# A change to a kernel

A Trainium2 kernel in raw Bass. Each change is traced through the code before it is run; then its result is given, and at the end why.

## The inputs

From the reference program:

~~~python
D_MODEL = 1024
BATCH = 1
SEQ = 256
DEPTH = 2
N_A_LAYERS = DEPTH // 2
N_B_LAYERS = DEPTH - N_A_LAYERS
CHUNK = 128
A_EXPAND = 2
A_WIDTH = A_EXPAND * D_MODEL
A_GROUPS = 16
A_GROUP_DIM = A_WIDTH // A_GROUPS
HEAD_DIM = 64
N_Q_HEADS = D_MODEL // HEAD_DIM
N_KV_HEADS = max(1, N_Q_HEADS // 8)
Q_PER_KV = N_Q_HEADS // N_KV_HEADS
B_WIDTH = N_Q_HEADS * HEAD_DIM
KV_WIDTH = N_KV_HEADS * HEAD_DIM
WINDOW = 128
ROPE_THETA = 10000.0
EPS = 1e-5
N_MIXERS = 2
N_RET_LAYERS = (DEPTH + 1) // 2
N_MLA_LAYERS = DEPTH // 2
DN_ALPHA = (2.0 * DEPTH) ** 0.25
DN_BETA = (8.0 * DEPTH) ** -0.25
LN_EPS = 1e-5
ROPE_BASE = 10000.0
RET_HEADS = 4
RET_DK = D_MODEL // RET_HEADS
RET_DV = 2 * RET_DK
RET_HK = RET_HEADS * RET_DK
RET_HV = RET_HEADS * RET_DV
RET_IN = 2 * RET_HK + 2 * RET_HV
RET_CHUNK = 128
MLA_HEADS = 8
MLA_NOPE = 128
MLA_ROPE = 64
MLA_VDIM = 128
MLA_Q_RANK = 384
MLA_KV_RANK = 256
MLA_IN = MLA_Q_RANK + MLA_KV_RANK + MLA_ROPE
MLA_QBLOCK = 128
PEER_HEADS = 8
def setup_inputs(seed=0):
    out = dict(first_inputs(seed))
    for name, value in second_inputs(seed + 1).items():
        if name != "x":
            out[name + "_2"] = value
    return out
def setup_inputs(seed=0):
    import zlib
    import numpy as np
    out = dict(_drawn_inputs(seed))
    spreads = {}
    factors = {'a_norm_g': 5.345,
     'a_ln_g': 8.0,
     'a_ln_b': 8.0,
     'a_bs': 8.0,
     'kv_norm_g': 8.0,
     'b_kv': 4.573,
     'b_norm_g': 8.0,
     'b_bq': 8.0,
     'b_sinks': 3.894,
     'ret_gn_g_2': 8.0,
     'ret_gn_b_2': 8.0,
     'mla_q_norm_2': 8.0,
     'mla_kv_norm_2': 8.0,
     'peer_u_2': 2.94}
    for name, (base, spread) in spreads.items():
        noise = np.random.default_rng([zlib.crc32(name.encode()), seed]).standard_normal(out[name].shape)
        drawn = base * np.exp(spread * noise) if base else spread * noise
        out[name] = __import__('jax').numpy.asarray(drawn.astype(out[name].dtype))
    for name, factor in factors.items():
        out[name] = (out[name] * factor).astype(out[name].dtype)
    return out
~~~

## The kernel

This version passes the check below. Parts that the changes do not touch are left out, as marked.

~~~python
from contextlib import ExitStack
import numpy as np
import concourse.bass as bass
from concourse import mybir
P = 128
T = 256
NB = T // P
D = 1024
DC = D // P
W_A = 2048
RING = 2
SPLIT = 4
GATED = 28
GROUPS = T // 4
EPS = 1e-5
ALPHA = 4.0 ** 0.25
HEADS_B, KVH, DH = 16, 2, 64
RET_H, RET_DK, RET_DV = 4, 256, 512
MLA_H, Q_RANK, KV_RANK, ROPE = 8, 384, 256, 64
PK_H, NKEYS, TOPK = 8, 128, 16
# ... lines 21 to 31 left out
PV_AFTER = {"b": [1, 3, 7, 11], "m": [1, 3, 5, 7]}
# ... lines 33 to 47 left out
X_STAGES = [
# ... lines 49 to 56 left out
def first_index(stages):
    at, out = 0, {}
# ... lines 59 to 62 left out
SLAB0, N_SLABS = first_index(SLAB_STAGES)
X0, _ = first_index(X_STAGES)
# ... lines 65 to 75 stand in the diff
COLS = [("a_g", 8), ("kv_g", 8), ("b_g", 8), ("gn_g", 16), ("gn_b", 16), ("m_qg", 3), ("m_kvg", 2), ("invf", 1)]
ROWS = [("ln_g", 2048), ("ln_b", 2048), ("bs", 2048), ("bq", 1024), ("bkv", 256), ("sinks", 16),
# ... lines 78 to 82 left out
def build(nc, h_kept, slabs, x_in, cols_in, rows_in, ws_in, keys_in, pos_row, pos_col, rope_in, diff_in, out):
# ... lines 84 to 87 left out
    with ctx:
        def sb(name, shape, dt=f32):
            return ctx.enter_context(nc.sbuf_tensor(name, shape, dt))
        made = {}
        def sem(name):
            if name not in made:
                made[name] = ctx.enter_context(nc.semaphore(name))
            return made[name]
# ... lines 96 to 100 left out
        big = sb("big", [P, NKEYS * T])
# ... lines 102 to 104 left out
        hT_hi = sb("hT_hi", [P, DC, T], f32r)
        hT_lo = sb("hT_lo", [P, DC, T], f32r)
# ... lines 107 to 113 left out
        rope_row = sb("rope_row", [P, NB, 2, 32])
        st = sb("st", [P, 8, 6])
        mv = sb("mv", [P, 8, 2])
        rstd = sb("rstd", [P, 8])
# ... lines 118 to 122 left out
        G = [ctx.enter_context(nc.psum_tensor(f"G{i}", [P, 512], f32)) for i in range(4)]
        X = [ctx.enter_context(nc.psum_tensor(f"X{i}", [P, 512], f32)) for i in range(4)]
# ... lines 125 to 134 left out
        def col(name, i):
            return cols[:, COL0[name] + i:COL0[name] + i + 1]
# ... lines 137 to 140 left out
        xs = area(0, NB, D)
        A_v = area(2048, NB, W_A)
        A_u = area(6144, 16, T)
        A_g = area(10240, 16, T)
        A_y = area(14336, 16, T)
# ... lines 146 to 148 left out
        A_yh = area_r("A_yh", 6144, 16, T)
        A_yl = area_r("A_yl", 2048, 16, T)
        hKV_hi = area_r("hKV_hi", 26624, DC, T)
        hKV_lo = area_r("hKV_lo", 17152, DC, T)
        fin_g = area(27648, D)
        lnw = area(30720, 2, D)
        ffn_w = area(8192, 2, D)
# ... lines 156 to 159 left out
        R_decay = area(32256, 8)
# ... lines 161 to 177 left out
        R_v = area(5120, NB, 2048)
        R_g = area(9216, 16, T)
        R_D = area(13312, RET_H, 512)
        R_s = area(15360, RET_H, NB, T)
        R_y = area(17408, NB, 2048)
        R_yT = area(21504, 16, T)
        R_yh = area_r("R_yh", 0, 16, T)
        R_yl = area_r("R_yl", 5120, 16, T)
        cosT, sinT = area(28928, T), area(29184, T)
        R_diff = area(26624, 2, 512)
        R_lg = area(32264, 6, 8)
# ... lines 189 to 232 left out
        half_done = sem("half_done")
        g_free = [sem(f"g_free{i}") for i in range(4)]
        x_full = sem("x_full")
        x_free = [sem(f"x_free{i}") for i in range(4)]
        dve_step, act_step, pool_step = sem("dve_step"), sem("act_step"), sem("pool_step")
        block = ctx.enter_context(nc.Block())
        def fours(eng, n):
            if n % 4 or n < 8:
                for j in range(n):
                    yield j, j
            else:
                with eng.Fori(0, n // 4) as it:
                    for j in range(4):
                        yield j, it * 4 + j
        def at(n, size):
            return bass.ds(n * size, size) if not isinstance(n, int) else slice(n * size, (n + 1) * size)
        def flat(ap):
            names = "abcd"[:len(ap.shape) - 1]
            return ap.rearrange(f"p {' '.join(names)} -> p ({' '.join(names)})")
        def x_tile(eng, stage, i):
            x = X0[stage] + i
            eng.wait_ge(x_full, x + 1)
            return X[x % 4], x_free[x % 4]
        def x_read(eng, stage, i=None):
            tiles = range(max(0, XTILES[stage] - 4), XTILES[stage]) if i is None else [i]
            for k in tiles:
                x = X0[stage] + k
                eng.wait_ge(x_free[x % 4], x // 4 + 1)
        def g_tile(eng, stage, j, n):
            s = SLAB0[stage] + j
            eng.wait_ge(half_done, n * 2 + 2 * (SLAB0[stage] + 1))
            return G[s % 4], g_free[s % 4]
# ... lines 265 to 276 left out
        R_a = area(29440, 4, 320)
# ... lines 278 to 281 left out
        def _(sp):
# ... lines 283 to 290 stand in the diff
            with sp.Fori(1, N_SLABS // RING) as it:
                for j in range(RING):
                    for half in range(2):
                        sp.wait_ge(split_ready, it * (2 * RING) + (2 * (j - RING) + half + 1))
                        load(j, half, slabs[bass.ds(it * RING + j, 1)].rearrange("a p n -> (a p) n"))
            for s in range(N_SLABS // RING * RING, N_SLABS):
# ... lines 297 to 306 stand in the diff
                if n % 4 or n < 8:
# ... lines 308 to 420 left out
            def transpose_rows(stage, src, chunks=DC, tiles=None):
                for i in range(XTILES[stage]) if tiles is None else tiles:
                    tile = x_begin(stage, i)
                    for a in range(min(2, chunks - 2 * i)):
                        for b in range(NB):
                            c = 2 * i + a
                            last = nc.tensor.transpose(tile[:, a * T + b * P:a * T + (b + 1) * P],
# ... lines 428 to 435 stand in the diff
                        last = nc.tensor.transpose(tile[:, c * P:(c + 1) * P], src[:, b, o:o + P], ident[:, :])
# ... lines 437 to 440 left out
            def attention(name, scores, transposes, values):
                for kind, k in attention_order(name):
# ... lines 443 to 445 left out
                    if kind == "v":
                        first = PV_AFTER[name][k - 1] + 1 if k else 0
# ... lines 448 to 458 left out
            hT = (hT_hi, hT_lo)
# ... lines 460 to 477 left out
            project_wide("a_out", (A_yh, A_yl), sem("a_y_ready"))
            transpose_block("b_tr", xs, "xs_b", 0)
            pe.wait_ge(sem("b_rest"), 2)
            lead_wide("b_q", hT, lambda: transpose_block("b_tr", xs, "xs_b", 1), lambda: pe.wait_ge(sem("b_rest"), 4))
# ... lines 482 to 543 left out
                tile = x_begin("r_y", i)
# ... lines 545 to 548 left out
            for n in (1, 2):
# ... lines 550 to 558 stand in the diff
                    transpose_block(f"p_tr{l}", h, f"h_mix{l}", b)
                x_read(pe, f"p_tr{l}")
# ... lines 561 to 667 left out
                        tile = x_begin("m_kv", i)
# ... lines 669 to 707 left out
        def _(act):
            def row(dst, name, loaded="rows_loaded", a=0, n=None):
                n = ROWN[name] if n is None else n
                src = rows_in[0:1, ROW0[name] + a:ROW0[name] + a + n]
                act.dma_start(dst, src.broadcast_to([P, n])).then_inc(sem(loaded), 16)
# ... lines 713 to 718 stand in the diff
            row(R_decay, "decay", "pos_loaded")
            row(R_invf, "invf_row", "pos_loaded")
            def split_half(s, half, r=0):
                j = s % 2
                act.wait_ge(slab_loaded[j][half], r * 32 + 16 * (s // 2 + 1))
                n = 2 * s + half - SPLIT
                if n >= 0:
                    act.wait_ge(half_done, r * 8 + (n + 1))
                nc.scalar.activation(w_hi[:, 2 * j + half, :], ring[j][:, half * 1024:(half + 1) * 1024],
                                     ACT.Copy).then_inc(hi_ready, 1)
            def split(s, r=0):
                for half in range(2):
                    split_half(s, half, r)
            def slabs_of(stage, first=0, count=None):
                count = SLABS[stage] if count is None else count
# ... lines 734 to 744 left out
            def only_split(stage, first=0, count=None):
                for _ in slabs_of(stage, first, count):
                    pass
# ... lines 748 to 750 left out
            def root_block(name, b):
                act.wait_ge(sem(f"var_{name}"), b + 1)
                nc.scalar.activation(rstd[:, b:b + 1], rstd[:, b:b + 1], ACT.Sqrt).then_inc(sem(f"std_{name}"), 1)
            def round_block(stage, to, b, g=None, done=None, after=None):
                for i in range(2):
                    tile, _ = x_tile(act, stage, 2 * b + i)
                    if after is not None:
                        act.wait_ge(sem(after), 2 * b + i + 1)
                    if g is None:
                        last = nc.scalar.activation(to[:, 4 * i:4 * i + 4, b * P:(b + 1) * P],
                                                    tile[:, :].rearrange("p (c t) -> p c t", c=4), ACT.Copy)
                    else:
                        for c in range(4):
# ... lines 764 to 770 stand in the diff
                if following:
                    split_half(s0, 0)
                root_block(name, 0)
                if following:
# ... lines 775 to 780 stand in the diff
                    tile, _ = x_tile(act, stage, i)
# ... lines 782 to 789 left out
            def take_T(stage, dst, tiles=(0, 2)):
                for i in tiles:
                    tile, free = x_tile(act, stage, i)
                    nc.scalar.activation(flat(dst[:, 2 * i:2 * i + 2, :]), tile[:, :], ACT.Copy).then_inc(free, 1)
            def take_cols(stage, dst, func=ACT.Copy, every=1, first=0, count=None):
                for j, n in slabs_of(stage, first, count):
# ... lines 796 to 802 stand in the diff
                for j in range(SLABS[stage]):
                    if j % 2:
                        take(j // 2, 0)
                    elif j and 1 in blocks:
# ... lines 807 to 812 stand in the diff
                for j, n in slabs_of(stage):
                    if j % every == 0:
                        tile, free = g_tile(act, stage, j, n)
                        nc.scalar.activation(dst[:, :, at(n, 256)], tile[:, :].rearrange("p (b n) -> p b n", b=NB),
                                             ACT.Copy).then_inc(free, 1)
            def attention(name, sinks, from_psum=None, round_to=None):
                for kind, k in attention_order(name):
# ... lines 820 to 834 left out
                    elif kind == "t":
                        tile, free = x_tile(act, stage, 0)
                        nc.scalar.activation(probsT[name][k], tile[:, :], ACT.Copy).then_inc(free, 1)
                    elif round_to is not None:
# ... lines 839 to 851 stand in the diff
            row(A_lnb, "ln_b")
            row(flat(A_bs), "bs")
            row(B_bq, "bq")
            row(B_bkv, "bkv")
# ... lines 856 to 879 stand in the diff
            only_split("b_kv")
# ... lines 881 to 884 left out
            nc.scalar.activation(flat(B_kTo)[64:128, :], tile[64:128, :], ACT.Copy).then_inc(free, 1)
            act.dma_start(flat(R_diff), diff_in).then_inc(sem("diff_loaded"), 16)
# ... lines 887 to 916 stand in the diff
                    nc.scalar.activation(flat(K_s[:, i // 4, 4 * (i % 4):4 * (i % 4) + 4, :]), tile[:, :],
                                         ACT.Copy).then_inc(free, 1)
# ... lines 919 to 939 left out
                def gelu_in_place(j, n):
                    tile, _ = g_tile(act, f"u{l}", j, n)
                    nc.scalar.activation(tile[:, :], tile[:, :], ACT.Gelu).then_inc(sem(f"gelu{l}"), 1)
                s0 = SLAB0[f"u{l}"] + GATED
                with act.Fori(0, 8) as it:
                    for j in range(4):
# ... lines 946 to 948 left out
                        split(s0 + j + RING, it)
# ... lines 950 to 965 stand in the diff
            round_T("m_ct", [M_cTh], ["m_qg"], 3)
# ... lines 967 to 976 left out
            for i in range(MLA_H):
                tile, free = x_tile(act, "m_kv", i)
                nc.scalar.activation(M_kn[:, i, :], tile[:, 0:T], ACT.Copy)
                nc.scalar.activation(M_v[:, :, i * P:(i + 1) * P], tile[:, T:].rearrange("p (b n) -> p b n", b=NB),
                                     ACT.Copy).then_inc(free, 1)
# ... lines 982 to 988 stand in the diff
            taken = [0]
            def link(ins):
                taken[0] += 1
                ins.then_inc(dve_step, 1)
                dve.wait_ge(dve_step, taken[0])
            V = nc.vector
            def stats(name, rows, centered, gathered=None, middle=None):
# ... lines 996 to 1012 left out
                else:
                    link(V.tensor_tensor(rstd[:, 0:n], mv[:, 0:n, 0], mv[:, 0:n, 0], ALU.mult))
                    V.scalar_tensor_tensor(rstd[:, 0:n], rstd[:, 0:n], EPS, mv[:, 0:n, 1], ALU.add,
                                           ALU.add).then_inc(sem(f"var_{name}"), 1)
                if middle is not None:
                    middle()
                dve.wait_ge(sem(f"std_{name}"), 1)
# ... lines 1020 to 1048 stand in the diff
                    dve.wait_ge(sem(rounded or f"rounded_{stage}"), 2 * b + i + 1)
                    if g is None:
                        last = V.tensor_tensor(lo[:, 4 * i:4 * i + 4, b * P:(b + 1) * P],
                                               tile[:, :].rearrange("p (c t) -> p c t", c=4),
                                               hi[:, 4 * i:4 * i + 4, b * P:(b + 1) * P], ALU.subtract)
                    else:
                        for c in range(4):
                            last = V.scalar_tensor_tensor(lo[:, 4 * i + c, b * P:(b + 1) * P], tile[:, c * P:(c + 1) * P],
                                                          col(g, 4 * i + c), hi[:, 4 * i + c, b * P:(b + 1) * P],
                                                          ALU.mult, ALU.subtract)
                    last.then_inc(sem(done) if done else free, 1)
# ... lines 1060 to 1072 left out
            def split(hi, lo, x):
                link(V.tensor_copy(hi, x))
                return V.tensor_tensor(lo, x, hi, ALU.subtract)
# ... lines 1076 to 1124 left out
            hT = (hT_hi, hT_lo)
            for b in range(NB):
                dve.wait_ge(sem(f"x_loaded{b}"), 16)
                for g in range(2):
                    last = V.bn_stats(st[:, 2 * b + g, :], h[:, b, g * 512:(g + 1) * 512])
# ... lines 1130 to 1136 stand in the diff
            dve.wait_ge(sem("pos_loaded"), 16 * 4)
            V.tensor_copy(R_a[:, 1, 0:T], pos_i[:, :])
# ... lines 1139 to 1153 left out
                            ).then_inc(sem("angles"), 1)
            dve.wait_ge(sem("decay_exp"), 1)
            V.tensor_scalar(R_lg[:, 1, :], R_lg[:, 0, :], -1.0, 1.0, ALU.mult, ALU.add).then_inc(sem("one_minus"), 1)
            dve.wait_ge(sem("one_minus"), 1)
# ... lines 1158 to 1161 left out
            dve.wait_ge(sem("decay_ln"), 1)
# ... lines 1163 to 1166 left out
                tile, free = w_tile(dve, "a_v", g, 1)
# ... lines 1168 to 1175 left out
                last = V.tensor_tensor(A_v[:, b, :], A_v[:, b, :], A_lng, ALU.mult)
            link(last)
# ... lines 1178 to 1187 stand in the diff
                y = A_y[:, 2 * i:2 * i + 2, :].rearrange("p a (b t) -> p a b t", b=NB)
                V.tensor_tensor(y, tile[:, :].rearrange("p (a b t) -> p a b t", a=2, b=NB),
                                bc(A_bs[:, 2 * i:2 * i + 2, :], 2, NB), ALU.add).then_inc(free, 1)
                x_read(dve, "a_sv", i)
                last = V.tensor_tensor(flat(A_y[:, 2 * i:2 * i + 2, :]), flat(A_y[:, 2 * i:2 * i + 2, :]),
                                       flat(A_u[:, 2 * i:2 * i + 2, :]), ALU.mult)
# ... lines 1194 to 1222 stand in the diff
            dve.wait_ge(sem("rope_loaded"), 16)
            dve.wait_ge(sem("rows_loaded"), 16 * 6)
            for i in range(4):
                g, b = i // 2, i % 2
                tile, free = w_tile(dve, "b_q", g, b)
                part = B_q[:, b, g * 512:(g + 1) * 512]
# ... lines 1229 to 1248 left out
            def b_masked(k):
                s, _ = units["b"][k]
# ... lines 1251 to 1256 left out
            def b_gated(k):
# ... lines 1258 to 1262 left out
                split(*[x[:, 4 * i:4 * i + 4, b * P:(b + 1) * P] for x in (B_yh, B_yl, B_yT)]
# ... lines 1264 to 1283 stand in the diff
                link(V.tensor_scalar(R_D[:, i, :], R_diff[:, 0, :], R_lg[:, 5, i:i + 1], None, ALU.mult))
                V.scalar_tensor_tensor(R_D[:, i, :], R_diff[:, 1, :], R_lg[:, 5, 4 + i:5 + i], R_D[:, i, :], ALU.mult,
                                       ALU.add).then_inc(sem("decay_arg"), 1)
            dve.wait_ge(sem("rotary_ready"), 1)
            for i in range(8):
                tile, free = g_tile(dve, "r_qk", i, i)
# ... lines 1290 to 1297 left out
            dve.sem_inc(sem("r_qk_ready"), 8)
            for i in range(RET_H):
                tile, free = x_tile(dve, "r_s", i)
# ... lines 1301 to 1331 stand in the diff
                    for i in range(n):
# ... lines 1333 to 1341 left out
            def experts(l):
# ... lines 1343 to 1397 left out
                def times_gelu(j, n, r):
                    s = SLAB0[f"u{l}"] + GATED + j
                    dve.wait_ge(sem(f"gelu{l}"), n + (1 - GATED))
                    V.tensor_tensor(big[:, at(n, 512)], G[s % 4][:, :], big[:, at(n, 512)], ALU.mult
                                    ).then_inc(g_free[s % 4], 1)
                    dve.wait_ge(g_free[s % 4], r + (tiles_before(s) + 1))
# ... lines 1404 to 1409 left out
                with dve.Fori(0, 8) as it:
                    for j in range(4):
                        for g in range(2):
                            hot2(g, it * 8 + (2 * j + g))
                        for g in range(2):
                            x = w0 + 2 * j + g - 2
                            dve.wait_ge(x_free[x % 4], it * 2 + (x // 4 + 1))
                        times_gelu(j, it * 4 + (GATED + j), it)
# ... lines 1418 to 1425 stand in the diff
                    V.tensor_copy(hT_hi[:, j, :], x).then_inc(sem(f"gated_hi{l}"), 1)
                    dve.wait_ge(sem(f"gated_hi{l}"), key + 1)
                    V.tensor_tensor(hT_lo[:, j, :], x, hT_hi[:, j, :], ALU.subtract).then_inc(sem(f"gated_split{l}"), 1)
                def rest_of_weights(j, it):
                    slot = (s0 + j // 2) % RING
# ... lines 1431 to 1438 stand in the diff
                        dve.wait_ge(half_done, it * 4 + (2 * s0 + j - 3))
                        gated(j, it * 4 + j)
                        rest_of_weights(j, it)
# ... lines 1442 to 1460 stand in the diff
            latents = [M_c[:, b, a:z] for a, z in ((0, Q_RANK), (Q_RANK, Q_RANK + KV_RANK)) for b in range(NB)]
# ... lines 1462 to 1482 left out
            def m_rest(i):
                tile, free = x_tile(dve, f"m_v{i}", 0)
                dve.wait_ge(sem("rounded_m"), i + 1)
                two = slice(2 * i, 2 * i + 2)
                V.tensor_tensor(flat(M_oTl[:, two, :]), tile[:, :], flat(M_oTh[:, two, :]), ALU.subtract).then_inc(free, 1)
            def m_unit(k):
# ... lines 1489 to 1500 stand in the diff
            taken = [0]
            def link(ins):
                taken[0] += 1
                ins.then_inc(pool_step, 1)
                pool.wait_ge(pool_step, taken[0])
# ... lines 1506 to 1511 left out
            def split(first, last):
# ... lines 1513 to 1557 left out
        n, _, k, width = s.shape
# ... lines 1559 to 1650 left out
~~~

## The check

Each version is built for the chip and then run in the instruction-level simulator with its race detector on. The run must end, and the outputs must be finite and agree with the reference within bounds. A version can fail by a data race, a semaphore race, a deadlock, NaN or inf, wrong values, a read of memory that it has not written, or a refusal by the build. The simulator fills memory that was never written with NaN and refuses most reads of bytes that still belong to an earlier tile. The race detector takes semaphore waits and drains, with what follows from them, as order. Queue order serves between TensorE's matmuls and transposes, except in the row-tile case below; on another engine it does not order a compute instruction's write after an earlier compute instruction's read, whatever the distance. It also counts as data races, when nothing orders them, two engines on one PSUM bank and 32-partition quadrant, reads included; two matmuls from different row tiles of one tiling mode into one bank and quadrant; and two Pool instructions in which different Q7 cores both read or both write the same 16 partitions, the cores being counted from each operand's start partition. A wait on an engine's compute instruction covers its earlier compute instructions. Most reads of SBUF or PSUM bytes last written under another tensor's name are refused, padding included.

## Change 1, to the kernel above

~~~diff
--- before.py
+++ after.py
@@ -65,11 +65,11 @@
 SLABS = dict(SLAB_STAGES)
 XTILES = dict(X_STAGES)
 def gives_tile(name, n):
-    return name not in ("v0", "v1", "m_q", "m_kv") and (name not in ("a_out", "r_out") or n % 4 >= 2)
+    return name not in ("v0", "v1", "m_q", "m_kv") and (name not in ("a_out", "r_out") or 2 <= n < 6)
 WIDE = {"a_v": 2, "a_out": 4, "b_q": 2, "b_out": 2, "r_v": 2, "r_out": 4, "m_out": 2}
 TAILS = ("a_out", "b_out", "r_out", "m_out")
 def wide_slab(stage, g, b):
-    return SLAB0[stage] + WIDE[stage] * (g + 1) - 2 + b
+    return SLAB0[stage] + WIDE[stage] - 2 + 2 * g + b
 def tiles_before(slab):
     return sum(1 for name, count in SLAB_STAGES for n in range(count)
                if gives_tile(name, n) and SLAB0[name] + n < slab and (SLAB0[name] + n) % 4 == slab % 4)
@@ -283,8 +283,7 @@
             def load(slot, half, slab):
                 cols1024 = slice(half * 1024, (half + 1) * 1024)
                 sp.dma_start(ring[slot][:, cols1024], slab[:, cols1024]).then_inc(slab_loaded[slot][half], 16)
-            for b in range(NB):
-                sp.dma_start(h[:, b, :], x_in[b * P:(b + 1) * P, :]).then_inc(sem(f"x_loaded{b}"), 16)
+            sp.dma_start(h[:, 0, :], x_in[0:P, :]).then_inc(sem("x_loaded0"), 16)
             for s in range(RING):
                 for half in range(2):
                     load(s, half, slabs[s])
@@ -297,10 +296,11 @@
                 for half in range(2):
                     sp.wait_ge(split_ready, 2 * (s - RING) + half + 1)
                     load(s % RING, half, slabs[s])
-            for b in range(NB):
-                sp.wait_ge(sem("h_ffn1"), b + 1)
-                sp.dma_start(out[b * P:(b + 1) * P, :], h[:, b, :]).then_inc(sem("out_stored"), 16)
-            sp.wait_ge(sem("out_stored"), 16 * NB)
+            for i in range(2 * NB):
+                b, half = i // 2, slice(i % 2 * 512, (i % 2 + 1) * 512)
+                sp.wait_ge(sem("h_ffn1"), i + 1)
+                sp.dma_start(out[b * P:(b + 1) * P, half], h[:, b, half]).then_inc(sem("out_stored"), 16)
+            sp.wait_ge(sem("out_stored"), 16 * 2 * NB)
         @block.tensor
         def _(pe):
             def rounds(n):
@@ -428,8 +428,8 @@
                                                        src[:, b, c * P:(c + 1) * P], ident[:, :])
                     last.then_inc(x_full, 1)
             def transpose_block(stage, src, ready, b):
-                pe.wait_ge(sem(ready), b + 1)
                 for i in range(2):
+                    pe.wait_ge(sem(ready), 2 * b + i + 1)
                     tile = x_begin(stage, 2 * b + i)
                     for c in range(4):
                         o = (4 * i + c) * P
@@ -550,9 +550,9 @@
                 project_slab(SLAB0["r_g"] + n, 0, hT, DC, False)
             for n in range(3, 8):
                 project_slab(SLAB0["r_g"] + n, 0, hT, DC, False)
-                if n == 3:
-                    pe.wait_ge(sem("r_yn_ready"), 1)
-                transpose_rows("r_yt", R_y, 16, tiles=(2 * n - 6, 2 * n - 5) if n < 6 else (n,))
+                for i in (2 * n - 6, 2 * n - 5) if n < 6 else (n,):
+                    pe.wait_ge(sem("r_yn_ready"), 2 * (i // 2) + 2)
+                    transpose_rows("r_yt", R_y, 16, tiles=(i,))
             project_wide("r_out", (R_yh, R_yl), sem("r_y_ready"))
             def experts(l):
                 for b in range(NB):
@@ -713,6 +713,7 @@
             def norm_weights(name, to):
                 row(to[:, 0, :], name, "lnw_loaded", 0, D)
                 row(to[:, 1, :], name, "lnw_loaded", D, D)
+            act.dma_start(h[:, 1, :], x_in[P:T, :]).then_inc(sem("x_loaded1"), 16)
             act.dma_start(cols[:, :], cols_in).then_inc(sem("cols_loaded"), 16)
             act.dma_start(pos_i, pos_row.broadcast_to([P, T])).then_inc(sem("pos_loaded"), 16)
             act.dma_start(posc_i, pos_col).then_inc(sem("pos_loaded"), 16)
@@ -764,7 +765,7 @@
                             last = nc.scalar.activation(to[:, 4 * i + c, b * P:(b + 1) * P], tile[:, c * P:(c + 1) * P],
                                                         ACT.Copy, scale=col(g, 4 * i + c))
                     last.then_inc(sem(done or f"rounded_{stage}"), 1)
-            def seam(stage, name, following):
+            def seam(stage, name, following, first=None):
                 s0 = SLAB0[following] if following else None
                 only_split(stage, SLABS[stage] // 4 * 4 - 4 if stage[0] == "v" else 0,
                            2 if stage[0] == "v" else SLABS[stage] - 2)
@@ -775,6 +776,8 @@
                     split_half(s0, 1)
                     split_half(s0 + 1, 0)
                     split_half(s0 + 1, 1)
+                if first is not None:
+                    first()
                 root_block(name, 1)
             def round_T(stage, to, scale=None, tiles=4):
                 for i in range(tiles):
@@ -796,7 +799,7 @@
                     if j % every == 0:
                         tile, free = g_tile(act, stage, (first + j) % 4, n)
                         nc.scalar.activation(flat(dst)[:, at(n, 512)], tile[:, :], func).then_inc(free, 1)
-            def take_wide(stage, dst, blocks):
+            def take_wide(stage, dst, blocks, then={}):
                 def take(g, b):
                     tile, free = w_tile(act, stage, g, b)
                     nc.scalar.activation(dst[:, b, g * 512:(g + 1) * 512], tile[:, :], ACT.Copy).then_inc(free, 1)
@@ -807,6 +810,8 @@
                         take(j // 2 - 1, 1)
                     if SLAB0[stage] + j + RING < N_SLABS:
                         split(SLAB0[stage] + j + RING)
+                    if j in then:
+                        then[j]()
                 if 1 in blocks:
                     take(SLABS[stage] // 2 - 1, 1)
             def take_rows(stage, dst, every=1):
@@ -839,13 +844,13 @@
                         tile, _ = x_tile(act, stage, 0)
                         nc.scalar.activation(flat(round_to[:, 2 * k:2 * k + 2, :]), tile[:, :], ACT.Copy
                                              ).then_inc(sem(f"rounded_{name}"), 1)
+            root_block("a", 0)
             split_half(0, 0)
-            root_block("a", 0)
+            root_block("a", 1)
             split_half(0, 1)
-            root_block("a", 1)
-            split_half(1, 0)
             act.wait_ge(sem("cols_loaded"), 16)
             round_block("a_tr", hT_hi, 0, "a_g")
+            split_half(1, 0)
             split_half(1, 1)
             round_block("a_tr", hT_hi, 1, "a_g")
             row(A_lng, "ln_g")
@@ -856,24 +861,38 @@
             row(B_sink, "sinks")
             act.dma_start(flat(A_ws), ws_in).then_inc(sem("ws_loaded"), 16)
             act.dma_start(B_rope, rope_in.rearrange("p (a b c) -> p a b c", a=NB, b=2)).then_inc(sem("rope_loaded"), 16)
-            act.wait_ge(sem("angles"), 1)
-            nc.scalar.activation(sinT, R_a[:, 2, 0:T], ACT.Sin)
-            nc.scalar.activation(cosT, R_a[:, 3, 0:T], ACT.Sin)
-            nc.scalar.activation(rope_row[:, :, 1, :], R_a[:, 2, T:].rearrange("p (b f) -> p b f", b=NB), ACT.Sin)
-            nc.scalar.activation(rope_row[:, :, 0, :], R_a[:, 3, T:].rearrange("p (b f) -> p b f", b=NB),
-                                 ACT.Sin).then_inc(sem("rotary_ready"), 1)
-            act.wait_ge(sem("pos_loaded"), 16 * 4)
-            nc.scalar.activation(R_lg[:, 0, :], R_decay, ACT.Exp).then_inc(sem("decay_exp"), 1)
-            act.wait_ge(sem("one_minus"), 1)
-            nc.scalar.activation(R_lg[:, 2, :], R_lg[:, 1, :], ACT.Ln).then_inc(sem("decay_ln"), 1)
-            take_wide("a_v", A_v, (0,))
-            take_cols("a_u", A_u, every=2, count=2)
+            def rotary_tables():
+                act.wait_ge(sem("angles"), 1)
+                nc.scalar.activation(sinT, R_a[:, 2, 0:T], ACT.Sin)
+                nc.scalar.activation(cosT, R_a[:, 3, 0:T], ACT.Sin)
+                nc.scalar.activation(rope_row[:, :, 1, :], R_a[:, 2, T:].rearrange("p (b f) -> p b f", b=NB), ACT.Sin)
+                nc.scalar.activation(rope_row[:, :, 0, :], R_a[:, 3, T:].rearrange("p (b f) -> p b f", b=NB),
+                                     ACT.Sin).then_inc(sem("rotary_ready"), 1)
+            def decay_logs():
+                act.wait_ge(sem("pos_loaded"), 16 * 4)
+                nc.scalar.activation(R_lg[:, 0, :], R_decay, ACT.Exp).then_inc(sem("decay_exp"), 1)
+                act.wait_ge(sem("one_minus"), 1)
+                nc.scalar.activation(R_lg[:, 2, :], R_lg[:, 1, :], ACT.Ln).then_inc(sem("decay_ln"), 1)
+            take_wide("a_v", A_v, (0,), {1: rotary_tables, 3: decay_logs})
+            take_cols("a_u", A_u, count=2)
             root("vn", 2)
-            take_cols("a_u", A_u, every=2, first=2, count=6)
-            take_cols("a_g", A_g, ACT.Silu)
-            seam("a_out", "b", "b_q")
-            for b in range(NB):
-                round_block("b_tr", hT_hi, b, "b_g")
+            take_cols("a_u", A_u, first=2, count=6)
+            for i in range(8):
+                s = SLAB0["a_g"] + i
+                act.wait_ge(half_done, 2 * (s + 1))
+                nc.scalar.activation(G[s % 4][:, :], G[s % 4][:, :], ACT.Silu).then_inc(sem("a_silu"), 1)
+                split(s + RING)
+                act.wait_ge(sem("a_times"), i + 1)
+                nc.scalar.activation(flat(A_yh[:, 2 * i:2 * i + 2, :]), G[s % 4][:, :], ACT.Copy
+                                     ).then_inc(sem("a_rounded"), 1)
+            def keep_residual(b):
+                for g in range(2):
+                    s = wide_slab("a_out", g, b)
+                    act.wait_ge(sem("xs_b"), 2 * b + g + 1)
+                    nc.scalar.activation(h[:, b, g * 512:(g + 1) * 512], G[s % 4][:, :], ACT.Copy).then_inc(g_free[s % 4], 1)
+            seam("a_out", "b", "b_q", lambda: (keep_residual(0), round_block("b_tr", hT_hi, 0, "b_g")))
+            keep_residual(1)
+            round_block("b_tr", hT_hi, 1, "b_g")
             for b in range(NB):
                 round_block("b_tr", hKV_hi, b, "kv_g", "rounded_kv", "b_rest")
             only_split("b_q")
@@ -887,30 +906,34 @@
             row(fin_g, "fin_g", "lnw_loaded")
             take_T("b_qtr", B_qT)
             attention("b", True)
-            seam("b_out", "fin", "r_v")
-            for b in range(NB):
-                round_block("r_tr", hT_hi, b)
+            seam("b_out", "fin", "r_v", lambda: round_block("r_tr", hT_hi, 0))
+            round_block("r_tr", hT_hi, 1)
+            take_wide("r_v", R_v, (0, 1), {0: lambda: norm_weights("mix0", lnw)})
             for i in range(RET_H):
+                only_split("r_qk", i, 1)
                 act.wait_ge(sem("decay_arg"), i + 1)
                 nc.scalar.activation(R_D[:, i, :], R_D[:, i, :], ACT.Exp).then_inc(sem("decay_ready"), 1)
-            norm_weights("mix0", lnw)
-            take_wide("r_v", R_v, (0, 1))
-            only_split("r_qk")
+            only_split("r_qk", RET_H, 4)
             take_cols("r_g", R_g, ACT.Silu, count=1)
             for i in range(8):
                 tile, free = x_tile(act, "r_y", i)
                 nc.scalar.activation(R_y[:, i % 2, (i // 2) * RET_DV:(i // 2 + 1) * RET_DV], tile[:, :],
                                      ACT.Copy).then_inc(free, 1)
-            take_cols("r_g", R_g, ACT.Silu, first=1, count=1)
             root("gn", 8)
-            take_cols("r_g", R_g, ACT.Silu, first=2, count=6)
-            seam("r_out", "mix0", "pq0")
+            take_cols("r_g", R_g, ACT.Silu, first=1, count=2)
+            for n in range(3, 8):
+                take_cols("r_g", R_g, ACT.Silu, first=n, count=1)
+                for i in (2 * n - 6, 2 * n - 5) if n < 6 else (n,):
+                    act.wait_ge(sem("r_times"), i + 1)
+                    x = X0["r_yt"] + i
+                    nc.scalar.activation(flat(R_yh[:, 2 * i:2 * i + 2, :]), X[x % 4][:, :], ACT.Copy
+                                         ).then_inc(sem("r_rounded"), 1)
+            seam("r_out", "mix0", "pq0", lambda: round_block("p_tr0", hT_hi, 0))
             def experts(l):
-                act.wait_ge(sem(f"h_mix{l}"), NB)
+                round_block(f"p_tr{l}", hT_hi, 1)
+                act.wait_ge(sem(f"h_mix{l}"), 2 * NB)
                 act.dma_start(flat(keysT), keys_in[l]).then_inc(sem(f"keys_loaded{l}"), 16)
                 act.dma_start(h_kept.rearrange("(b p) d -> p b d", p=P), h[:, :, :]).then_inc(sem(f"h_kept{l}"), 16)
-                for b in range(NB):
-                    round_block(f"p_tr{l}", hT_hi, b)
                 take_cols(f"pq{l}", K_q)
                 for i in range(8):
                     tile, free = x_tile(act, f"p_s{l}", i)
@@ -950,16 +973,22 @@
                 act.wait_ge(x_full, w0 + GROUPS)
                 act.dma_start(h[:, :, :], h_kept.rearrange("(b p) d -> p b d", p=P)).then_inc(sem(f"h_back{l}"), 16)
                 for n in range(GATED + 32, 64):
+                    if n == 63:
+                        act.wait_ge(half_done, 2 * SLAB0[f"v{l}"] - 1)
+                        for j in range(4):
+                            nc.scalar.activation(hT_hi[:, j, :], big[:, at(j, T)], ACT.Copy).then_inc(sem(f"gated_hi{l}"), 1)
                     gelu_in_place(n % 4, n)
                     split(SLAB0[f"u{l}"] + n + RING)
                 only_split(f"v{l}", 0, 40)
                 act.wait_ge(sem(f"gated_split{l}"), 40)
                 norm_weights(f"ffn{l}", ffn_w)
                 only_split(f"v{l}", 40, 20)
-                seam(f"v{l}", f"ffn{l}", "m_in" if l == 0 else None)
+                if l == 0:
+                    seam("v0", "ffn0", "m_in", lambda: round_block("m_tr", hT_hi, 0))
+                else:
+                    seam("v1", "ffn1", None)
             experts(0)
-            for b in range(NB):
-                round_block("m_tr", hT_hi, b)
+            round_block("m_tr", hT_hi, 1)
             norm_weights("mix1", lnw)
             take_rows("m_in", M_c)
             root("cn", 4)
@@ -982,7 +1011,7 @@
                 if i % 4 == 3:
                     split(SLAB0["m_out"] + i // 4)
             attention("m", False, float(P + ROPE) ** -0.5, M_oTh)
-            seam("m_out", "mix1", "pq1")
+            seam("m_out", "mix1", "pq1", lambda: round_block("p_tr1", hT_hi, 0))
             experts(1)
         @block.vector
         def _(dve):
@@ -1020,29 +1049,31 @@
                 link(V.reciprocal(rstd[:, 0:n], rstd[:, 0:n]))
             def variance(name, b, centered):
                 link(V.bn_aggr(mv[:, b, :], st[:, 2 * b:2 * b + 2, :].rearrange("p a b -> p (a b)")))
-                r = rstd[:, b:b + 1]
+                mean, var, r = mv[:, b, 0:1], mv[:, b, 1:2], rstd[:, b:b + 1]
                 if centered:
-                    V.tensor_scalar(r, mv[:, b, 1:2], EPS, None, ALU.add).then_inc(sem(f"var_{name}"), 1)
+                    V.tensor_scalar(r, var, EPS, None, ALU.add).then_inc(sem(f"var_{name}"), 1)
                 else:
-                    link(V.tensor_tensor(r, mv[:, b, 0:1], mv[:, b, 0:1], ALU.mult))
-                    V.scalar_tensor_tensor(r, r, EPS, mv[:, b, 1:2], ALU.add, ALU.add).then_inc(sem(f"var_{name}"), 1)
+                    link(V.tensor_scalar(r, mean, mean, EPS, ALU.mult, ALU.add))
+                    V.tensor_scalar(r, r, var, None, ALU.add).then_inc(sem(f"var_{name}"), 1)
             def inverse_root(name, b):
                 dve.wait_ge(sem(f"std_{name}"), b + 1)
                 link(V.reciprocal(rstd[:, b:b + 1], rstd[:, b:b + 1]))
-            def centre(w, b):
-                link(V.scalar_tensor_tensor(h[:, b, :], h[:, b, :], mv[:, b, 0:1], w[:, 0, :], ALU.subtract, ALU.mult))
-            def scale_shift(name, w, b):
-                V.scalar_tensor_tensor(h[:, b, :], h[:, b, :], rstd[:, b:b + 1], w[:, 1, :], ALU.mult,
-                                       ALU.add).then_inc(sem(f"h_{name}"), 1)
-            def norm_block(name, w, b, between=None):
+            def half_row(t, b, g):
+                return t[:, b, g * 512:(g + 1) * 512]
+            def norm_block(name, tiles, w, b, between=None):
                 variance(name, b, True)
                 if between is not None:
                     between()
-                centre(w, b)
+                for g, (tile, _) in enumerate(tiles):
+                    last = V.scalar_tensor_tensor(tile, tile, mv[:, b, 0:1], w[:, 0, g * 512:(g + 1) * 512],
+                                                  ALU.subtract, ALU.mult)
+                link(last)
                 inverse_root(name, b)
-                scale_shift(name, w, b)
-            def normed(name, dst, src, b):
-                V.tensor_scalar(dst[:, b, :], src[:, b, :], rstd[:, b:b + 1], None, ALU.mult).then_inc(sem(name), 1)
+                for g, (tile, free) in enumerate(tiles):
+                    V.scalar_tensor_tensor(half_row(h, b, g), tile, rstd[:, b:b + 1], w[:, 1, g * 512:(g + 1) * 512],
+                                           ALU.mult, ALU.add).then_inc(sem(f"h_{name}"), 1)
+                    dve.wait_ge(sem(f"h_{name}"), 2 * b + g + 1)
+                    dve.sem_inc(free, 1)
             def rest_block(stage, hi, lo, b, g=None, rounded=None, done=None):
                 for i in range(2):
                     tile, free = x_tile(dve, stage, 2 * b + i)
@@ -1130,7 +1161,9 @@
                 link(last)
                 variance("a", b, False)
                 inverse_root("a", b)
-                normed("xs_a", xs, h, b)
+                for g in range(2):
+                    V.tensor_scalar(half_row(xs, b, g), half_row(h, b, g), rstd[:, b:b + 1], None,
+                                    ALU.mult).then_inc(sem("xs_a"), 1)
             dve.wait_ge(sem("cols_loaded"), 16)
             for b in range(NB):
                 rest_block("a_tr", *hT, b, "a_g")
@@ -1178,10 +1211,6 @@
             for b in range(NB):
                 last = V.tensor_tensor(A_v[:, b, :], A_v[:, b, :], A_lnb, ALU.add)
             last.then_inc(sem("vn_ready"), 1)
-            for j, n in fours(dve, 8):
-                if j % 2:
-                    tile, free = g_tile(dve, "a_u", j, n)
-                    V.tensor_copy(flat(A_u)[:, at(n, 512)], tile[:, :]).then_inc(free, 1)
             g_read(dve, "a_u")
             for i in range(8):
                 tile, free = x_tile(dve, "a_sv", i)
@@ -1194,29 +1223,34 @@
             link(last)
             for i in range(8):
                 s = SLAB0["a_g"] + i
-                dve.wait_ge(g_free[s % 4], tiles_before(s) + 1)
                 two = slice(2 * i, 2 * i + 2)
-                link(V.tensor_tensor(flat(A_y[:, two, :]), flat(A_y[:, two, :]), flat(A_g[:, two, :]), ALU.mult))
-                split(flat(A_yh[:, two, :]), flat(A_yl[:, two, :]), flat(A_y[:, two, :])).then_inc(sem("a_y_ready"), 1)
+                dve.wait_ge(sem("a_silu"), i + 1)
+                V.tensor_tensor(G[s % 4][:, :], G[s % 4][:, :], flat(A_y[:, two, :]), ALU.mult).then_inc(sem("a_times"), 1)
+                dve.wait_ge(sem("a_rounded"), i + 1)
+                V.tensor_tensor(flat(A_yl[:, two, :]), G[s % 4][:, :], flat(A_yh[:, two, :]), ALU.subtract
+                                ).then_inc(sem("a_y_ready"), 1)
+                dve.wait_ge(sem("a_y_ready"), i + 1)
+                dve.sem_inc(g_free[s % 4], 1)
             def add_part(stage, alpha, g, b):
-                part = h[:, b, g * 512:(g + 1) * 512]
                 tile, free = w_tile(dve, stage, g, b)
-                V.scalar_tensor_tensor(part, part, alpha, tile[:, :], ALU.mult, ALU.add).then_inc(free, 1)
-                dve.wait_ge(free, tiles_before(wide_slab(stage, g, b)) + 1)
-                link(V.bn_stats(st[:, 2 * b + g, :], part))
+                link(V.scalar_tensor_tensor(tile[:, :], half_row(h, b, g), alpha, tile[:, :], ALU.mult, ALU.add))
+                link(V.bn_stats(st[:, 2 * b + g, :], tile[:, :]))
+                return tile[:, :], free
             def add_first(stage, alpha):
-                for b in range(NB):
-                    add_part(stage, alpha, 0, b)
-            add_first("a_out", 1.0)
-            add_part("a_out", 1.0, 1, 0)
+                return [add_part(stage, alpha, 0, b) for b in range(NB)]
+            def normed(tiles, b):
+                for g, (tile, _) in enumerate(tiles):
+                    V.tensor_scalar(half_row(xs, b, g), tile, rstd[:, b:b + 1], None, ALU.mult).then_inc(sem("xs_b"), 1)
+            first = add_first("a_out", 1.0)
+            tiles = [first[0], add_part("a_out", 1.0, 1, 0)]
             variance("b", 0, False)
             inverse_root("b", 0)
-            normed("xs_b", xs, h, 0)
-            add_part("a_out", 1.0, 1, 1)
+            normed(tiles, 0)
+            tiles = [first[1], add_part("a_out", 1.0, 1, 1)]
             variance("b", 1, False)
             rest_block("b_tr", *hT, 0, "b_g", done="b_rest")
             inverse_root("b", 1)
-            normed("xs_b", xs, h, 1)
+            normed(tiles, 1)
             rest_block("b_tr", *hT, 1, "b_g", done="b_rest")
             for b in range(NB):
                 rest_block("b_tr", hKV_hi, hKV_lo, b, "kv_g", "rounded_kv")
@@ -1264,20 +1298,22 @@
                       ).then_inc(sem("b_y_ready"), 1)
             g_read(dve, "b_g")
             attention("b", True, b_masked, b_gated)
-            def final_norm(b):
+            def final_norm(tiles, b):
                 inverse_root("fin", b)
-                V.scalar_tensor_tensor(h[:, b, :], h[:, b, :], rstd[:, b:b + 1], fin_g, ALU.mult,
-                                       ALU.mult).then_inc(sem("h_b"), 1)
-            add_first("b_out", 1.0)
-            add_part("b_out", 1.0, 1, 0)
+                for g, (tile, free) in enumerate(tiles):
+                    V.scalar_tensor_tensor(half_row(h, b, g), tile, rstd[:, b:b + 1], fin_g[:, g * 512:(g + 1) * 512],
+                                           ALU.mult, ALU.mult).then_inc(sem("h_b"), 1)
+                    dve.wait_ge(sem("h_b"), 2 * b + g + 1)
+                    dve.sem_inc(free, 1)
+            first = add_first("b_out", 1.0)
+            tiles = [first[0], add_part("b_out", 1.0, 1, 0)]
             dve.wait_ge(sem("lnw_loaded"), 16)
             variance("fin", 0, False)
-            final_norm(0)
-            add_part("b_out", 1.0, 1, 1)
+            final_norm(tiles, 0)
+            tiles = [first[1], add_part("b_out", 1.0, 1, 1)]
             variance("fin", 1, False)
             rest_block("r_tr", *hT, 0)
-            final_norm(1)
-            dve.wait_ge(sem("h_b"), 2)
+            final_norm(tiles, 1)
             rest_block("r_tr", *hT, 1)
             dve.wait_ge(sem("diff_loaded"), 16)
             for i in range(RET_H):
@@ -1301,31 +1337,41 @@
                 dve.wait_ge(sem("decay_ready"), i + 1)
                 V.scalar_tensor_tensor(flat(R_s[:, i, :, :]), tile[:, :], RET_DK ** -0.5, R_D[:, i, :], ALU.mult,
                                        ALU.mult).then_inc(free, 1)
-            x_read(dve, "r_y")
             groups = [R_y[:, i % 2, (i // 2) * RET_DV:(i // 2 + 1) * RET_DV] for i in range(8)]
-            stats("gn", groups, True)
             for i, g in enumerate(groups):
-                last = V.tensor_scalar(g, g, mv[:, i, 0:1], rstd[:, i:i + 1], ALU.subtract, ALU.mult)
-            last.then_inc(sem("r_yn_ready"), 1)
+                x_read(dve, "r_y", i)
+                link(V.bn_stats(st[:, i, :], g))
+                link(V.bn_aggr(mv[:, i, :], st[:, i, :]))
+            V.tensor_scalar(rstd[:, 0:8], mv[:, 0:8, 1], EPS, None, ALU.add).then_inc(sem("var_gn"), 1)
+            dve.wait_ge(sem("std_gn"), 1)
+            link(V.reciprocal(rstd[:, 0:8], rstd[:, 0:8]))
+            for i, g in enumerate(groups):
+                V.tensor_scalar(g, g, mv[:, i, 0:1], rstd[:, i:i + 1], ALU.subtract, ALU.mult
+                                ).then_inc(sem("r_yn_ready"), 1)
+            def r_rest(i):
+                x, two = X0["r_yt"] + i, slice(2 * i, 2 * i + 2)
+                dve.wait_ge(sem("r_rounded"), i + 1)
+                V.tensor_tensor(flat(R_yl[:, two, :]), X[x % 4][:, :], flat(R_yh[:, two, :]), ALU.subtract
+                                ).then_inc(sem("r_y_ready"), 1)
+                dve.wait_ge(sem("r_y_ready"), i + 1)
+                dve.sem_inc(x_free[x % 4], 1)
             for i in range(8):
                 s = SLAB0["r_g"] + i
-                dve.wait_ge(g_free[s % 4], tiles_before(s) + 1)
                 tile, free = x_tile(dve, "r_yt", i)
                 for a in range(2):
-                    c = 2 * i + a
-                    last = V.tensor_scalar(R_yT[:, c, :], tile[:, a * T:(a + 1) * T], col("gn_g", c), col("gn_b", c),
-                                           ALU.mult, ALU.add)
-                last.then_inc(free, 1)
-                x_read(dve, "r_yt", i)
-                two = slice(2 * i, 2 * i + 2)
-                link(V.tensor_tensor(flat(R_yT[:, two, :]), flat(R_yT[:, two, :]), flat(R_g[:, two, :]), ALU.mult))
-                split(flat(R_yh[:, two, :]), flat(R_yl[:, two, :]), flat(R_yT[:, two, :])).then_inc(sem("r_y_ready"), 1)
-            add_first("r_out", ALPHA)
+                    c, half = 2 * i + a, tile[:, a * T:(a + 1) * T]
+                    last = V.tensor_scalar(half, half, col("gn_g", c), col("gn_b", c), ALU.mult, ALU.add)
+                link(last)
+                dve.wait_ge(g_free[s % 4], tiles_before(s) + 1)
+                V.tensor_tensor(tile[:, :], tile[:, :], flat(R_g[:, 2 * i:2 * i + 2, :]), ALU.mult
+                                ).then_inc(sem("r_times"), 1)
+                if i:
+                    r_rest(i - 1)
+            r_rest(7)
+            first = add_first("r_out", ALPHA)
             dve.wait_ge(sem("lnw_loaded"), 16 * 3)
             for b in range(NB):
-                add_part("r_out", ALPHA, 1, b)
-                norm_block("mix0", lnw, b)
-            dve.wait_ge(sem("h_mix0"), NB)
+                norm_block("mix0", [first[b], add_part("r_out", ALPHA, 1, b)], lnw, b)
             def top16(src, best, index):
                 n = len(src)
                 for k in range(2):
@@ -1418,8 +1464,13 @@
                         for g in range(2):
                             times_gates(j, g, it)
                 x_read(dve, f"p_w{l}")
-                for j in range(64 - GATED - 32):
+                for j in range(63 - GATED - 32):
                     times_gelu(j, GATED + 32 + j, 8)
+                for key in range(4):
+                    dve.wait_ge(sem(f"gated_hi{l}"), key + 1)
+                    V.tensor_tensor(hT_lo[:, key, :], big[:, at(key, T)], hT_hi[:, key, :], ALU.subtract
+                                    ).then_inc(sem(f"gated_split{l}"), 1)
+                times_gelu(63 - GATED - 32, 63, 8)
                 s0 = SLAB0[f"v{l}"]
                 def gated(j, key):
                     x = big[:, at(key, T)]
@@ -1431,8 +1482,6 @@
                     dve.wait_ge(hi_ready, it * 4 + (2 * s0 + j + 1))
                     V.tensor_tensor(w_lo[:, 2 * slot + j % 2, :], ring[slot][:, (j % 2) * 1024:(j % 2 + 1) * 1024],
                                     w_hi[:, 2 * slot + j % 2, :], ALU.subtract).then_inc(split_ready, 1)
-                for j in range(4):
-                    gated(j, j)
                 dve.wait_ge(split_ready, 2 * (s0 + RING))
                 with dve.Fori(1, 32) as it:
                     for j in range(4):
@@ -1442,19 +1491,17 @@
                 dve.wait_ge(sem(f"h_back{l}"), 16)
                 dve.wait_ge(sem("lnw_loaded"), 16 * (5 if l == 0 else 9))
                 def add_experts(b):
+                    tiles = []
                     for d in range(2):
-                        i = 2 * b + d
-                        tile, free = x_tile(dve, f"p_y{l}", i)
-                        part = h[:, b, d * 512:(d + 1) * 512]
-                        V.scalar_tensor_tensor(part, part, ALPHA, tile[:, :], ALU.mult, ALU.add).then_inc(free, 1)
-                        x_read(dve, f"p_y{l}", i)
-                        last = V.bn_stats(st[:, i, :], part)
+                        tile, free = x_tile(dve, f"p_y{l}", 2 * b + d)
+                        link(V.scalar_tensor_tensor(tile[:, :], half_row(h, b, d), ALPHA, tile[:, :], ALU.mult, ALU.add))
+                        last = V.bn_stats(st[:, 2 * b + d, :], tile[:, :])
+                        tiles.append((tile[:, :], free))
                     link(last)
-                add_experts(0)
-                norm_block(f"ffn{l}", ffn_w, 0)
-                add_experts(1)
-                norm_block(f"ffn{l}", ffn_w, 1, (lambda: rest_block("m_tr", *hT, 0)) if l == 0 else None)
-                dve.wait_ge(sem(f"h_ffn{l}"), NB)
+                    return tiles
+                norm_block(f"ffn{l}", add_experts(0), ffn_w, 0)
+                norm_block(f"ffn{l}", add_experts(1), ffn_w, 1,
+                           (lambda: rest_block("m_tr", *hT, 0)) if l == 0 else None)
             experts(0)
             rest_block("m_tr", *hT, 1)
             g_read(dve, "m_in")
@@ -1489,12 +1536,10 @@
                 tile, _ = x_tile(dve, f"m_s{k}", 0)
                 return tile[:, :].rearrange("p (b k) -> p b k", b=NB)
             attention("m", False, m_unit, m_rest)
-            add_first("m_out", ALPHA)
+            first = add_first("m_out", ALPHA)
             dve.wait_ge(sem("lnw_loaded"), 16 * 7)
             for b in range(NB):
-                add_part("m_out", ALPHA, 1, b)
-                norm_block("mix1", lnw, b)
-            dve.wait_ge(sem("h_mix1"), NB)
+                norm_block("mix1", [first[b], add_part("m_out", ALPHA, 1, b)], lnw, b)
             experts(1)
         @block.gpsimd
         def _(pool):
~~~

### Trace

1. Hunks in diff order.
 - `gives_tile`/`wide_slab`: four-wide stages put their tiles on slabs 2 to 5 instead of 2, 3, 6, 7 (G banks, `tiles_before`).
 - SP: `h[:, 1]` load moves to ACT; output stored in half rows on `h_ffn1`.
 - PE: `transpose_block` waits per half row; `r_yt` waits `r_yn_ready` per pair.
 - ACT: `seam` gains `first`, `take_wide` gains `then`; start order, rotary tables, `a_u`, `a_g`, residual copy, `r_v`, `r_qk`, `r_g`, experts and gated keys 0 to 3 are rearranged.
 - DVE: norms work in place on PSUM tiles; `a_g`, `a_out`, `b_out`, `r_out`, `p_y`, `m_out` follow; the group norm is split per group.

2. `wide_slab` for width 2 gives 2g+b before and after. For width 4 it now gives 2, 3, 4, 5, which modulo 4 are four different banks whatever the stage's start. Since `add_first` holds two tiles while two more arrive, four live tiles need four banks, and they have them. `w_tile` and `project_wide` are left out, so which `half_done` value `w_tile` waits on cannot be read here.

3. Loads and stores. `x_loaded1` still receives one increment of 16, and DVE waits 16 for each b. The output loop waits `h_ffn1` at 1 to 4; `norm_block` increments it once per half row, four in all. `out_stored` reaches 64, which is 16 * 2 * NB.

4. `transpose_block` waits `2 * b + i + 1`. The half row i spans columns i*512 to i*512+511, and o = (4i+c)*128 stays inside it. Producers `xs_a`, `xs_b`, `h_b`, `h_mix`, `h_ffn0` all now increment twice per block. Counts 1, 2, 3, 4 match.

5. Rotary and decay order. `rotary_tables` runs at j = 1 of `a_v` and waits `angles`; DVE produces those after `a_tr` and `pos_loaded`, before it takes any `a_v` tile. `decay_logs` runs at j = 3, after `split` of slab 5, which needs only slab 3 finished. Does DVE waiting on `decay_exp` block slab 3? The four `a_v` tiles are the first users of four banks, so no free from DVE is needed. That closes.

6. `a_g`: ACT waits `half_done` 2*(s+1), applies Silu in place, and increments `a_silu`; DVE multiplies in place after it (`a_times`); ACT rounds into `A_yh` (`a_rounded`); DVE subtracts and then raises `g_free`. Each access to the bank is behind a wait on the previous engine. One PSUM input per DVE instruction, and the other is SBUF. `A_yh` lies on `A_u` (6144), whose last reads end before `link(last)`, ahead of the first `a_times`. `A_yl` lies on `A_v`, read by the `a_sv` matmuls, whose tiles DVE has taken. ACT now stalls on `a_times`, which needs all eight `a_sv` tiles; the PE lines that place `a_sv` among the slabs are left out, so a cycle there can be neither shown nor excluded.

7. `keep_residual`. With b = 0 it waits `xs_b` 1 and 2, copies the tile to `h`, and raises `g_free`. DVE's `normed` read of each tile carries that increment. DVE reads `h` again at `b_out`; it has by then waited on the rounding of `b_tr` block 1, which ACT issues after `keep_residual(1)`. A wait on an ACT instruction covers the earlier ones, so the write is ordered. `b_q`'s block-0 banks were held by `a_out` block-0 tiles, which `first` releases before `root_block(name, 1)`; DVE posts `var_b` 2 before it waits for rounding. No cycle.

8. `r_v`. Old order: ACT waited `decay_arg` 1 to 4, ran Exp four times, and only then issued `norm_weights("mix0", lnw)`. New order: `take_wide("r_v", R_v, (0, 1), {0: lambda: norm_weights("mix0", lnw)})` comes first. Does `lnw` share bytes with anything still live? `lnw = area(30720, 2, D)` covers 30720 to 32767, the end of `big` (128*256 = 32768). Its second row starts at 31744. `R_lg = area(32264, 6, 8)` covers 32264 to 32311; row 5 is 32304 to 32311, column 560 onward of that second row.

9. Who reads `R_lg[:, 5, ...]`, and when? DVE does: `rest_block("r_tr", *hT, 1)`, then `dve.wait_ge(sem("diff_loaded"), 16)`, then for i = 0 to 3 `V.tensor_scalar(R_D[:, i, :], R_diff[:, 0, :], R_lg[:, 5, i:i + 1], ...)` and a second instruction reading `R_lg[:, 5, 4 + i:5 + i]`, which carries `decay_arg`. For i = 0 the columns are 32304 and 32308, for i = 3 they are 32307 and 32311.

10. What precedes the DMA on ACT? At j = 0 there is `split(SLAB0["r_v"] + 2)`, whose second half waits `half_done` at 2*SLAB0["r_v"] + 2, that is, slab 0 of `r_v` finished. At most that stands after DVE's `rest_block("r_tr", *hT, 1)`, which feeds the matmuls. The `R_D` instructions come after it on DVE, and slab 0 does not consume `R_D`. `row` itself has no wait: `act.dma_start(dst, ...)` issues at once. The `decay_arg` waits now stand after the whole of `take_wide`.

11. Could another edge cover it? In the reverse direction, DVE would need to wait for the DMA, but its `lnw_loaded` wait at 48 comes after `r_out`. So the DMA write of 31744 to 32767 and the DVE reads of 32304 to 32311 are unordered in both directions. The same bytes would also carry a layer-norm weight into the decay exponent if the DMA landed early. This is a data race between DMA write and DVE read.

12. Remaining places. `r_g`: at i DVE raises `r_times`, then runs `r_rest(i - 1)`, so tile 4's reuse of an X bank waits on `r_rest(0)`, which runs at i = 1; no cycle. `R_yl` (5120) replaces `R_v` only after `r_y` tiles were read. Gated keys: ACT waits `half_done` 2*SLAB0["v"] - 1, the first half of the last u slab, and then writes chunks 0 to 3 of `hT_hi`; the exact chunk order in that slab is left out. DVE follows `gated_hi` per key.

13. `norm_block` in place: `dve.wait_ge(sem(f"h_{name}"), 2 * b + g + 1)` precedes `dve.sem_inc(free, 1)`, so the bank is released after its last read. Operands are one PSUM tensor, one `[P,1]` scalar and one SBUF weight row, with fp32 output, which meets the Trainium skill's PSUM page on four-byte writes and one PSUM tensor input.

14. Weighing. The moved `mix0` load in steps 8 to 11 loses its only ordering against `R_lg` on every schedule, because no wait chain exists. The `a_sv` placement and `w_tile` remain unseen risks, but nothing printed establishes them. The forecast is a data race on `big` between the `lnw` DMA and the decay arguments.

Verdict before the run: it fails with a data race (chance of passing: 6 in 100).

### Result

The version failed with a data race.

~~~text
RaceCondition: Single-core race (core 0)
WRITE(big) without proper synchronization with prior op READ(big) which is DVE instruction #353, but this WRITE is only synchronized with DVE instructions through #352. The current op is SDMA packets on HWDGE queue of Activation (qActDynamicHW) engines 0,1,2,3,4,5,6,7,8,9,10,11,12,13,14,15 (#17 on engine 0).
Prior Instruction I-10154 : DVE TensorScalarPtr wait:S[diff_loaded]>=16 out=[dt.float32@big_set+13312:[[32768, 128], [1, 512]]] in=[dt.float32@big_set+26624:[[32768, 128], [1, 512]], dt.float32@big_set+32304:[[32768, 128], [1, 1]]] op0=AluOpType.mult reverse0=False op1=AluOpType.bypass reverse1=False apply_transpose=False is_tensor_scalar_addr=False is_scalar_tensor_tensor=False is_tensor_tensor_scan=False negate_second_output=False  update:S[dve_step]++1
Current Instruction I-7227 : ACT DMACopy out=[dt.float32@big_set+31744:[[32768, 128], [1, 1024]]] in=[dt.float32@rows_in_set+9528:[[0, 128], [1, 1024]]] queue=qActDynamicHW mode=Copy oob_is_err=True cce_op=AluOpType.bypass single_packet=False ant_dge_precooked=True  update:S[lnw_loaded]+=16
~~~

## Trying a fix

Steps 8 to 11 found it: DMACopy I-7227 writes `big` from 31744, 1024 columns, over column 32304, which DVE #353 (I-10154) reads as `R_lg[:, 5, 0:1]`. The load must follow ACT's `decay_arg` wait at 4, which covers all eight such reads.

~~~diff
--- before.py
+++ after.py
@@ -909,9 +909,10 @@
             seam("b_out", "fin", "r_v", lambda: round_block("r_tr", hT_hi, 0))
             round_block("r_tr", hT_hi, 1)
-            take_wide("r_v", R_v, (0, 1), {0: lambda: norm_weights("mix0", lnw)})
+            take_wide("r_v", R_v, (0, 1))
             for i in range(RET_H):
                 only_split("r_qk", i, 1)
                 act.wait_ge(sem("decay_arg"), i + 1)
                 nc.scalar.activation(R_D[:, i, :], R_D[:, i, :], ACT.Exp).then_inc(sem("decay_ready"), 1)
+            norm_weights("mix0", lnw)
             only_split("r_qk", RET_H, 4)
             take_cols("r_g", R_g, ACT.Silu, count=1)
~~~

The load of both rows now follows `decay_arg` at 4, which DVE raises after its last read of row 5 of `R_lg`. The `lnw_loaded` total stays 48 before `mix0`, and no DVE step before `decay_arg` needs the load, so no cycle appears. The moved Exp and `r_v` order stay. The remaining risk is a second fault in unseen lines, such as the in-place PSUM norms, the gated keys or `w_tile`. Chance of passing: 77 in 100.

The patched version failed with a data race.

~~~text
RaceCondition: Single-core race (core 0)
READ(big) without proper synchronization with prior op WRITE(big) which is DVE instruction #1171, but this READ is only synchronized with DVE instructions through #1170.
Prior Instruction I-11439 : DVE TensorTensor out=[dt.float32@big_set:R[DVE_tmp_11444][[32768, 128], [256, 128], [1, 4]]] in=[dt.float32@X3_set:[[512, 128], [1, 128], [128, 4]], dt.float32@big_set:R[DVE_tmp_11444][[32768, 128], [256, 128], [1, 4]]] op=AluOpType.mult  update:S[x_free1]++1
Current Instruction I-8241 : ACT Activation wait:S[half_done]>=297 out=[dt.float32r@hT_hi_set:[[2048, 128], [1, 256]]] in=[dt.float32@big_set:[[32768, 128], [1, 256]], 0, 1, 0] func=ActivationFunctionType.Copy  update:S[gated_hi0]++1
~~~

### A second try, on top of the first

The first fault is gone; one it hid now shows. ACT I-8241 reads `big` from column 0, key 0, into `hT_hi` after `half_done` at 297, the first half of slab 148, tile 63. That bank was last held by tile 59, so this wait proves only that DVE passed `times_gelu` of tile 59. In the last `Fori` turn the `times_gates` calls follow it and rewrite four columns of every key: I-11439, DVE #1171, is one, beyond the covered #1170. Change 1 set this off by moving the first four roundings to ACT, ahead of DVE's later increments. ACT has to wait for the `x_free` increments of the last `p_w` tiles, as DVE does with `x_read`. Waiting there keeps the early rounding, and serves both layers.

~~~diff
--- before.py
+++ after.py
@@ -977,4 +977,5 @@
                     if n == 63:
                         act.wait_ge(half_done, 2 * SLAB0[f"v{l}"] - 1)
+                        x_read(act, f"p_w{l}")
                         for j in range(4):
                             nc.scalar.activation(hT_hi[:, j, :], big[:, at(j, T)], ACT.Copy).then_inc(sem(f"gated_hi{l}"), 1)
~~~

`x_read` waits on all four `x_free` counts, so every `times_gates` write precedes the four ACT reads. ACT has already waited for all `p_w` tiles to be full and has issued the Gelu of tile 59, so DVE can finish without ACT and no cycle appears. Later `x_free` increments for `p_y` follow DVE's `gated_hi` wait, hence this wait. The risk is a further hidden fault in the feed-forward tail or layer two. Chance of passing: 80 in 100.

The patched version passed the check.

The run confirms both repairs and shows no third fault under this check; it was not run on a chip. The patch cures both races: each wait covers the last DVE access concerned. It gives up part of the change: the `mix0` load starts after the `r_v` slabs and the decay exponentials, and ACT waits for the `p_w` tiles before the four early copies. The `x_read` line serves both layers.

## Why change 1 failed

The deciding rule is that one engine's compute and another engine's compute or DMA are ordered only by semaphore waits and drains, with what follows from them: the Trainium skill's big-picture page calls unsynchronised access to the same memory a real hazard. Before the change, ACT issued the `mix0` load after its fourth `decay_arg` wait, so the old bytes had been read.

The second fault falls under the same rule: a wait on PE's count carries only the DVE work that PE's own earlier waits had covered, directly or through another engine. Before the change DVE did the first four roundings itself, after its own `x_read(dve, f"p_w{l}")`.

On a chip an early DMA would put a norm weight into a decay exponent (not run).

The trace in hindsight. The forecast was right. Steps 8 to 11 decided it: the ranges, the offset 560 and the `half_done` value recount correctly, and the first message names exactly that pair. Step 5 has a false count: "The four `a_v` tiles are the first users of four banks". `A_v` is 2048 wide in two blocks, so at 512 columns a tile there are 8; the first four use the banks first. Its closure stands, since slab 3 is among them. Step 6's `a_sv` placement, step 2's `w_tile` and step 12's chunk order rested on left-out lines. The patched version keeps the lines of steps 2 and 6 unchanged and passes, so neither place fails the check. The second run showed a fault that the trace missed. Step 12 looked at the `hT_hi` writes at n = 63 and did not ask what orders the reads of `big` in the same instructions after DVE's work on the `p_w` tiles.

To carry over. When a DMA load into an overlaid area is moved earlier, list every earlier reader and writer of those bytes, under other names too, and find what orders each of them before the issue. When work moves to another engine, ask the same of its own reads and writes: what orders the last write of each source, and the last access to each destination, before it?
